# A change to a kernel

A Trainium2 kernel in Tile. Each change is traced through the code before it is run; then its result is given, and at the end why.

## The inputs

From the reference program:

~~~python
D_MODEL = 1024
BATCH = 1
SEQ = 2048
DEPTH = 1
GLA_HEADS = 4
GLA_VAL_WIDTH = D_MODEL // 2
GLA_DV = GLA_VAL_WIDTH // GLA_HEADS
GLA_DK = GLA_DV // 2
GLA_KEY_WIDTH = GLA_HEADS * GLA_DK
GLA_GATE_RANK = 16
GLA_TAU = 16.0
GLA_CHUNK = 64
ATT_WIDTH = D_MODEL - GLA_VAL_WIDTH
ATT_HEAD_DIM = 64
ATT_HEADS = ATT_WIDTH // ATT_HEAD_DIM
ROT_DIM = ATT_HEAD_DIM // 4
ROPE_THETA = 500000.0
DILATED_PATTERNS = ((128, 1), (512, 4), (2048, 16))
MIX_WIDTH = GLA_VAL_WIDTH + ATT_WIDTH
IN_WIDTH = 2 * GLA_KEY_WIDTH + 2 * GLA_VAL_WIDTH + 2 * GLA_GATE_RANK + 3 * ATT_WIDTH
MOE_GROUPS = 4
MOE_EXPERTS_PER_GROUP = 8
MOE_N_EXPERTS = MOE_GROUPS * MOE_EXPERTS_PER_GROUP
MOE_TOP_K = 2
MOE_D_FF = D_MODEL // 2
MOE_BLOCK = 128
EPS = 1e-6
NEG_INF = -1e30
kernel_name = 'hybrid_gla_dilated_attn_hier_moe'
_drawn_inputs = setup_inputs
def setup_inputs(seed: int = 0) -> dict:
    key = jax.random.key(seed)
    ks = jax.random.split(key, 18)
    def nrm(k, shape, scale):
        return jax.random.normal(k, shape, jnp.float32) * scale
    return {
        'x': nrm(ks[0], (BATCH, SEQ, D_MODEL), 1.0),
        'norm1_w': 1.0 + nrm(ks[1], (DEPTH, D_MODEL), 0.02),
        'w_in': nrm(ks[2], (DEPTH, D_MODEL, IN_WIDTH), D_MODEL ** -0.5),
        'gla_fwd_gate_w': nrm(ks[3], (DEPTH, GLA_GATE_RANK, GLA_KEY_WIDTH), GLA_GATE_RANK ** -0.5),
        'gla_fwd_gate_b': nrm(ks[4], (DEPTH, GLA_KEY_WIDTH), 0.1),
        'gla_bwd_gate_w': nrm(ks[5], (DEPTH, GLA_GATE_RANK, GLA_KEY_WIDTH), GLA_GATE_RANK ** -0.5),
        'gla_bwd_gate_b': nrm(ks[6], (DEPTH, GLA_KEY_WIDTH), 0.1),
        'gla_norm_w': 1.0 + nrm(ks[7], (DEPTH, GLA_DV), 0.02),
        'w_out': nrm(ks[8], (DEPTH, MIX_WIDTH, D_MODEL), MIX_WIDTH ** -0.5),
        'norm2_w': 1.0 + nrm(ks[9], (DEPTH, D_MODEL), 0.02),
        'router_group_w': nrm(ks[10], (DEPTH, D_MODEL, MOE_GROUPS), D_MODEL ** -0.5),
        'router_group_b': nrm(ks[11], (DEPTH, MOE_GROUPS), 0.01),
        'router_expert_w': nrm(ks[12], (DEPTH, MOE_GROUPS, D_MODEL, MOE_EXPERTS_PER_GROUP), D_MODEL ** -0.5),
        'router_expert_b': nrm(ks[13], (DEPTH, MOE_GROUPS, MOE_EXPERTS_PER_GROUP), 0.01),
        'expert_w_gate': nrm(ks[14], (DEPTH, MOE_N_EXPERTS, D_MODEL, MOE_D_FF), D_MODEL ** -0.5),
        'expert_w_up': nrm(ks[15], (DEPTH, MOE_N_EXPERTS, D_MODEL, MOE_D_FF), D_MODEL ** -0.5),
        'expert_w_down': nrm(ks[16], (DEPTH, MOE_N_EXPERTS, MOE_D_FF, D_MODEL), MOE_D_FF ** -0.5),
        'final_norm_w': 1.0 + nrm(ks[17], (D_MODEL,), 0.02),
    }
def setup_inputs(seed=0):
    import zlib
    import numpy as np
    out = dict(_drawn_inputs(seed))
    spreads = {}
    factors = {'router_group_b': 4.781, 'router_expert_b': 3.526, 'final_norm_w': 2.877}
    for name, (base, spread) in spreads.items():
        noise = np.random.default_rng([zlib.crc32(name.encode()), seed]).standard_normal(out[name].shape)
        drawn = base * np.exp(spread * noise) if base else spread * noise
        out[name] = __import__('jax').numpy.asarray(drawn.astype(out[name].dtype))
    for name, factor in factors.items():
        out[name] = (out[name] * factor).astype(out[name].dtype)
    return out
~~~

## The kernel

This version passes the check below. Parts that the changes do not touch are left out, as marked.

~~~python
import math
from contextlib import ExitStack
from itertools import zip_longest
import numpy as np
import concourse.bass as bass
import concourse.tile as tile
from concourse import mybir
from concourse.bass import ds
from concourse.masks import make_identity
from concourse._compat import with_exitstack
F32 = mybir.dt.float32
F32R = mybir.dt.float32r
# ... lines 13 to 19 left out
PSUM = bass.MemoryType.PSUM
DRAM = bass.MemoryType.DRAM
P = 128
S = 2048
D = 1024
KD = D // P
NQ = 4
TQ = S // NQ
# ... lines 28 to 30 left out
NWIDE = 16
# ... lines 32 to 46 left out
MAN = {mybir.EngineType.PE, mybir.EngineType.Activation, mybir.EngineType.DVE}
FDVE = (1, 3, 6, 8, 11, 13, 15)
WRB = 3
PRE_AT = 8
EARLY = {1: 13, 2: 13, 3: 15}
# ... lines 52 to 58 stand in the diff
    return ap.bitcast(F32)
def host_constants():
    t = np.arange(S, dtype=np.float32)
    inv = np.float32(500000.0) ** (-(np.arange(0, 16, 2, dtype=np.float32) / np.float32(16)))
    ang = t[:, None] * inv.astype(np.float32)[None, :]
    cos, sin = np.cos(ang).T.astype(np.float32), np.sin(ang).T.astype(np.float32)
    one, zero = np.ones((48, S), np.float32), np.zeros((48, S), np.float32)
    ropec = np.tile(np.concatenate([cos, cos, one], 0), (2, 1))
# ... lines 67 to 70 left out
    amask = np.concatenate(mid + [band(np.arange(128), np.arange(128))], 1)
    import ml_dtypes
    return {"ropec": np.ascontiguousarray(ropec), "ropes": np.ascontiguousarray(ropes),
            "amask": amask.astype(ml_dtypes.bfloat16)}
@with_exitstack
def tile_trunk(ctx, tc, x, norm1_w, w_in, gfw, gfb, gbw, gbb, gnw, w_out, norm2_w, rgw, rgb, rew, reb,
               ewg, ewu, ewd, fnw, ropec, ropes, amask, out):
    nc = tc.nc
    V, A, G, T, SY = nc.vector, nc.scalar, nc.gpsimd, nc.tensor, nc.sync
    dr = ctx.enter_context(tc.tile_pool(name="dr", bufs=1, space=DRAM))
# ... lines 81 to 87 stand in the diff
    ggS = scratch("gg", (S, 512))
# ... lines 89 to 95 stand in the diff
    uS2 = scratch("u2", (S, D))
    xS = scratch("xlist", (2, NE))
    cp = ctx.enter_context(tc.tile_pool(name="cp", bufs=1, reuse_waits="tile"))
    ident = cp.tile([P, P], F32, name="ident")
    make_identity(nc, ident)
    mhalf = cp.tile([P, 16], F32, name="mhalf")
# ... lines 102 to 107 left out
    def load_twice(eng, dst, src):
        for e in range(2):
            eng.dma_start(dst[64 * e:64 * e + 64], src)
    ident_swap = [(i + 8) % 16 if i < 16 else i for i in range(32)]
    def split(dst_hi, dst_lo, src, low=None):
        A.copy(dst_hi, src)
        (low or V).tensor_tensor(dst_lo, src, f32(dst_hi), op=ALU.subtract)
    def w_stat(pm, u, w, m0, m, cuts=1):
        ps = pm.tile([P, 512], F32, name="psm")
        (uh, ul), (wh, wl) = u, w
        for c in range(cuts):
            ts = slice(512 // cuts * c, 512 // cuts * (c + 1))
# ... lines 120 to 124 left out
    def x_stat(pm, u, w, i, n):
        ps = pm.tile([P, 512], F32, name="psm")
        (uh, ul), (wh, wl) = u, w
        sl = slice(i * P, (i + 1) * P)
        for k in range(KD):
            T.matmul(ps[:, :n], uh[:, k, sl], wh[:, k, :n], start=(k == 0), stop=False)
# ... lines 131 to 138 stand in the diff
        if p == 2:
            return (lambda t: t[:, b::16]), (lambda t: duo(t, b)), am[:, 768:896], 0
        st, c, j, nj = (1, 0, b, 16) if p == 0 else (4, *divmod(b, 4), 4)
        k0 = min(max(P * j - 64, 0), P * nj - 256)
# ... lines 143 to 171 stand in the diff
        wr = ca.enter_context(tc.tile_pool(name="wr", bufs=WRB, reuse_waits="tile"))
        pm = ca.enter_context(tc.tile_pool(name="pm", bufs=4, space=PSUM, reuse_waits="tile"))
        pool_w = {}
        def load_w(pool, c0, n, low=None):
            wh = pool.tile([P, KD, pool_w[pool]], F32R, name="wh")[:, :, :n]
            wl = pool.tile([P, KD, pool_w[pool]], F32R, name="wl")[:, :, :n]
            for k in range(0, KD, 2):
                raw = wr.tile([P, 2, 288], F32, name="wraw")[:, :, :n]
                SY.dma_start(raw, winr[:, k:k + 2, c0:c0 + n])
                split(wh[:, k:k + 2], wl[:, k:k + 2], raw, low)
            return wh, wl
        with ExitStack() as c1:
            wa = c1.enter_context(tc.tile_pool(name="wa", bufs=4, reuse_waits="tile"))
            ev = c1.enter_context(tc.tile_pool(name="ev", bufs=2, reuse_waits="tile"))
            xp = c1.enter_context(tc.tile_pool(name="xp", bufs=2, reuse_waits="tile"))
            sm = c1.enter_context(tc.tile_pool(name="sm", bufs=4, reuse_waits="tile"))
            pt = c1.enter_context(tc.tile_pool(name="pt", bufs=2, space=PSUM, reuse_waits="tile"))
# ... lines 189 to 193 left out
            def norm_tile(q, i):
                if i == 0:
                    U[q] = [up[q % 2].tile([P, KD, TQ], F32R, name=n) for n in ("uhi", "ulo")]
                xt = XT.pop((q, i))
                xs = xp.tile([P, D], F32, name="xs")
                ss = sm.tile([P, 1], F32, name="ss")
                A.activation(xs, xt, AF.Square, accum_out=ss)
# ... lines 201 to 205 left out
            def turn_tile(q, i, xs):
                uhi, ulo = U[q]
                for hf in range(2):
                    ps = pt.tile([P, 4, P], F32, name="pst")
                    for j in range(4):
                        k = 4 * hf + j
                        T.transpose(ps[:, j, :], xs[:, k * P:(k + 1) * P], ident)
                    split(uhi[:, 4 * hf:4 * hf + 4, i * P:(i + 1) * P], ulo[:, 4 * hf:4 * hf + 4, i * P:(i + 1) * P], ps)
# ... lines 214 to 216 left out
            def att_pair(q, u, w, m, name, j, cs, sn):
                dh, dl = (qS[:, 64:128], qS[:, 0:64]) if name == "q" else (khS, klS)
# ... lines 219 to 224 left out
                V.tensor_tensor(ra, ps, cs, op=ALU.mult)
                G.tensor_tensor(rb, rb, sn, op=ALU.mult)
                V.tensor_tensor(ra, ra, rb, op=ALU.add)
                split(hi, lo, ra)
                for src, dst in ((f32(hi), dh), (f32(lo), dl)):
                    for e in range(2):
                        G.dma_start(dst[2 * j + e, :, q * TQ:(q + 1) * TQ], src[64 * e:64 * e + 64])
            def rope_load(q):
                ct = [ev.tile([P, 512], F32, name=n) for n in ("cs", "sn")]
                for t, src in zip(ct, (ropec, ropes)):
# ... lines 235 to 241 stand in the diff
                x_load(0, i)
            xs = norm_tile(0, 0)
            for i in range(4):
                if i == 0:
                    wq.append(load_w(wa, C_AQ, 256, G))
# ... lines 247 to 251 left out
            for q in range(NQ):
                cs, sn = rope_load(q)
                xs = None
                for n in range(8):
                    if len(wq) < 4 and n % 2 == 0:
                        wq.append(load_w(wa, (C_AQ, C_AQ, C_AK, C_AK)[n // 2 + 1] + 256 * ((n // 2 + 1) % 2), 256))
# ... lines 258 to 261 left out
                        else:
                            turn_tile(q + 1, n // 2, xs)
                    att_pair(q, U[q], wq[n // 2], n % 2, "qk"[n // 4], n % 4, cs, sn)
        cg = ctx.enter_context(ExitStack())
        gr = cg.enter_context(tc.tile_pool(name="gr", bufs=1, side="right", reuse_waits="tile"))
# ... lines 267 to 272 stand in the diff
            V.memset(raw, 0.0)
            for i in range(0, 96, 32):
                SY.dma_start(raw[i:i + 16, :, 0:64], gfw[0].rearrange("r (g d) -> r g d", g=4))
                SY.dma_start(raw[i + 16:i + 32, :, 64:128], gbw[0].rearrange("r (g d) -> r g d", g=4))
            A.copy(w2, raw)
            V.tensor_tensor(w2[32:64], raw[32:64], f32(w2[32:64]), op=ALU.subtract)
# ... lines 279 to 283 left out
        def quarters():
            return [slice(512 * c, 512 * c + 512) for c in range(4)]
        def gla_decay(g, pS):
            tab = gr.tile([P, 2 * S], F32, name="tab")
            ta, tb = tab[:, 0:S], tab[:, S:2 * S]
            for sl in quarters():
                lr = gr.tile([96, 512], F32R, name="lr", bufs=2)
                G.dma_start(lr, lrS[:, sl])
                ps = pS.tile([P, 512], F32, name="psg")
                T.matmul(ps, w2[:, g, :], lr, start=True, stop=True)
                A.activation(ta[:, sl], ps, AF.Abs, bias=gb[:, g:g + 1])
                V.tensor_scalar(tb[:, sl], ps, gb[:, g:g + 1], 0.0, op0=ALU.add, op1=ALU.min)
                yield
            for f, kw in ((AF.Exp, {"scale": -1.0}), (AF.Ln, {"bias": 1.0})):
                for hf in range(2):
                    hs = slice(1024 * hf, 1024 * hf + 1024)
                    A.activation(ta[:, hs], ta[:, hs], f, **kw)
                    if f == AF.Exp:
                        yield
            dec = gr.tile([P, 32], F32, name="dec", bufs=2)
            e3 = tb.rearrange("p (n t) -> p n t", t=64)
            blocks = lambda t: t.rearrange("p (n t) -> p n t", t=64)
            for sl in quarters():
                G.tensor_tensor(tb[:, sl], tb[:, sl], ta[:, sl], op=ALU.subtract)
                yield
                for r, o in ((slice(0, 64), slice(None)), (slice(64, 128), slice(None, None, -1))):
                    V.tensor_tensor_scan(ta[r, sl][:, o], rm[r, o], tb[r, sl][:, o], 0.0,
                                         op0=ALU.mult, op1=ALU.add)
                A.activation(tb[:, sl], ta[:, sl], AF.Exp, scale=1.0 / 16)
                A.activation(ta[:, sl], ta[:, sl], AF.Exp, scale=-1.0 / 16)
                yield
# ... lines 315 to 317 left out
        with ExitStack() as c2:
            wp = c2.enter_context(tc.tile_pool(name="wp", bufs=2, reuse_waits="tile"))
            ev = c2.enter_context(tc.tile_pool(name="ev2", bufs=2, reuse_waits="tile"))
            lp = c2.enter_context(tc.tile_pool(name="lp", bufs=1, reuse_waits="tile"))
# ... lines 322 to 325 left out
            def load_quarter(q):
                uhi, ulo = [up[1 - q].tile([P, KD, TQ], F32R, name=n) for n in ("uhi", "ulo")]
                for k in range(0, KD, 2):
                    for t, src in ((uhi, uS[0]), (ulo, uS[1])):
                        coming.append((t[:, k:k + 2].rearrange("p k t -> p (k t)"), src[q][:, k * TQ:(k + 2) * TQ]))
# ... lines 331 to 336 left out
            def low_rank(q, lt):
                ps = pg1.tile([P, 512], F32, name="psg")
                for i in range(4):
                    T.transpose(ps[0:32, P * i:P * i + P], lt[:, i], ident)
                hi, lo = [ev.tile([P, 512], F32, name="ef")[0:32] for _ in range(2)]
                A.copy(hi.bitcast(F32R), ps[0:32])
                V.tensor_tensor(lo, ps[0:32], hi, op=ALU.subtract)
                for i, t in enumerate((hi, hi, lo)):
                    G.dma_start(lrS[32 * i:32 * i + 32, q * TQ:(q + 1) * TQ], t)
            def tok_group(q, u, w, dst, d0, n):
                e = ev.tile([P, 4, 256], F32, name="et")
                if n > 256:
                    lt = ev.tile([P, 4, 32], F32, name="el", bufs=1)
                for i in range(4):
                    ps = x_stat(pm, u, w, i, n)
                    if n > 256:
                        V.tensor_copy(lt[:, i], ps[:, 256:n])
# ... lines 354 to 359 left out
                if dst is ggS:
                    A.activation(e, e, AF.Silu)
                    eb = e.rearrange("p i (g n) -> p (i g) n", n=P)
                    G.tensor_tensor(eb, eb, nw2[:, None, :].to_broadcast([P, 8, P]), op=ALU.mult)
                    pump(6)
                if n > 256:
                    low_rank(q, lt)
                t0 = q * TQ
                G.dma_start(dst[t0:t0 + TQ, d0:d0 + 256].rearrange("(i p) n -> p i n", p=P), e)
            pa = c2.enter_context(tc.tile_pool(name="pa", bufs=2, reuse_waits="tile"))
            sp = c2.enter_context(tc.tile_pool(name="sp", bufs=4, reuse_waits="tile"))
            pS = c2.enter_context(tc.tile_pool(name="pS", bufs=3, space=PSUM, reuse_waits="tile"))
            MX = {}
            KK = [pa.tile([P, 2, S], F32R, name=f"kk{i}", bufs=1) for i in range(2)]
            for t in KK:
                G.memset(f32(t)[0:64, 1], 0.0)
            def maxima_load(h):
                aq = pa.tile([P, S], F32R, name="aq")
                kk = KK[h % 2]
                G.dma_start(aq, qS[h, 0:128])
                load_twice(G, kk[:, 0], khS[h])
                G.dma_start(kk[64:128, 1], klS[h])
                MX[h] = aq, kk
            def maxima(h):
                aq, kk = MX.pop(h)
                for p in range(3):
                    for b0 in range(0, 16, 2):
                        if p == 0 and b0 == 4 and h < 7:
                            maxima_load(h + 1)
                        ps = pS.tile([P, 512], F32, name="psS")
                        for i in range(2):
                            qa, ka, _, _ = block(p, b0 + i)
                            o = ps[:, i * 256:i * 256 + 256]
                            if p == 2:
                                T.matmul(o, qa(aq), kk[:, :, b0 + i::16], start=True, stop=True)
                            else:
                                T.matmul(o, qa(aq), ka(kk[:, 0]), start=True, stop=False)
                                T.matmul(o, qa(aq), ka(kk[:, 1]), start=False, stop=True)
                        for i in range(2):
                            o, n = ps[:, i * 256:i * 256 + 256], P if p == 2 else 256
                            ma = block(p, b0 + i)[2]
                            st = sp.tile([P, 256], F32, name="st")
                            col = p * 128 + h * 16 + b0 + i
# ... lines 403 to 410 stand in the diff
                    yield from maxima(h)
            work1 = all_maxima()
            decay_constants()
            pg1 = c2.enter_context(tc.tile_pool(name="pg1", bufs=1, space=PSUM, reuse_waits="tile"))
            decay0 = gla_decay(0, pg1)
            def pump(n):
                for _ in range(n):
# ... lines 418 to 424 left out
            nxt = load_w(wp, *jobs[0][1:3])
            for n, (q, c0, nc_, dst, d0) in enumerate(jobs):
                w = nxt
                if nc_ > 256 and q in (3, 1):
                    U[q // 2] = load_quarter(q // 2)
# ... lines 430 to 436 stand in the diff
                    nxt = load_w(wp, *jobs[n + 1][1:3])
                if d0 is None:
                    for m in range(2):
                        feat_group(q, U[q], w, 128 * m, 128, dst, 128 * m)
                        pump(3)
                else:
                    tok_group(q, U[q], w, dst, d0, nc_)
                if q == 0 and nc_ == 256:
                    for _ in range(3):
                        next(decay0, None)
            for _ in decay0:
# ... lines 448 to 452 left out
    with ExitStack() as cb:
        vp = cb.enter_context(tc.tile_pool(name="vp", bufs=3, reuse_waits="tile"))
        pp = cb.enter_context(tc.tile_pool(name="pp", bufs=PPB, reuse_waits="tile"))
        gp = cb.enter_context(tc.tile_pool(name="gp", bufs=1, reuse_waits="tile"))
        gs = cb.enter_context(tc.tile_pool(name="gs", bufs=2, reuse_waits="tile"))
        psS = cb.enter_context(tc.tile_pool(name="psS", bufs=PSS, space=PSUM, reuse_waits="tile"))
        psO = cb.enter_context(tc.tile_pool(name="psO", bufs=PSO, space=PSUM, reuse_waits="tile"))
        psG = cb.enter_context(tc.tile_pool(name="psG", bufs=PSG, space=PSUM, reuse_waits="tile"))
        BB = [[pb[e].tile([P, S], F32R, name=n) for n in ("bq", "bk")] for e in range(2)]
# ... lines 462 to 473 stand in the diff
            vt = vp.tile([P, 16, 64], F32, name="vt")
            cols = slice(64 * h, 64 * h + 64)
            if p == 0:
                SY.dma_start(vt, vS[:, cols].rearrange("(b p) n -> p b n", p=P))
            elif p == 1:
# ... lines 479 to 483 left out
        def wout_load(k):
            raw = vp.tile([P, D], F32, name="vt")
            SY.dma_start(raw, w_out[0, k * P:(k + 1) * P, :])
            t = pb[k // 4].tile([P, 2, D], F32R, name=("aq", "ak", "bq", "bk")[k % 4])
            A.copy(t[:, 0], raw)
            (G if k < 4 else V).tensor_tensor(t[:, 1], raw, f32(t[:, 0]), op=ALU.subtract)
            WO.append(t)
# ... lines 491 to 498 stand in the diff
                    yield h, 0, (b, b + 8)
                for b in range(8):
                    yield h, 1, (b, b + 8)
                for c in (0, 4, 1, 5, 2, 6, 3, 7):
                    yield h, 2, (c, c + 8)
        def att_scores(h, p, blocks):
            if h not in ATT:
                ATT[h] = att_load(h)
            aq, ak, bq, bk = ATT[h]
            ps = psS.tile([P, 512], F32, name="psS")
            pt = pp.tile([P, 512], F32, name="pt")
            sv, pv = [t.rearrange("p (e n) -> p e n", n=256) for t in (ps, pt)]
            m = [block(p, b)[2] for b in blocks]
            n, o = (P, P * (blocks[0] % 2)) if p == 2 else (256, 0)
            mask = lambda e, k: m[e][:, None, :].to_broadcast([P, k, n])
            if p or blocks[0] not in (0, 7):
                ATT["last"] = T.matmul(sv[:, :, o:o + n], identb, mask(0, 2), start=True, stop=False, skip_group_check=True)
            else:
                for e in range(2):
                    ATT["last"] = T.matmul(sv[:, e:e + 1, o:o + n], identb, mask(e, 1), start=(e == 0), stop=False, skip_group_check=True)
            for e, b in enumerate(blocks):
                ks, qs, _, _ = block(p, b)
                T.matmul(sv[:, e], ks(ak), qs(aq), start=False, stop=False, skip_group_check=True)
                T.matmul(sv[:, e], ks(bk), qs(bq), start=False, stop=True, skip_group_check=True)
            if p < 2:
                z = 16 >> 2 * p
                A.activation(pv.rearrange("p e (z l) -> p e l z", z=z), sv.rearrange("p e (l z) -> p e l z", z=z), AF.Exp, scale=0.125)
            else:
                A.activation(pv[:, :, 0:n], sv[:, :, o:o + n], AF.Exp, scale=0.125)
            return pt
        def att_values(h, p, blocks, pts):
            if (h, p) not in VAL:
# ... lines 531 to 545 stand in the diff
                cs = lambda k: slice(None) if p == 0 else slice(b // 4, 4 * k, 4)
                for m in range(2):
                    x, y = max(l0, 64 * m), min(l0 + n, 64 * m + 64)
                    if x < y:
# ... lines 550 to 580 stand in the diff
        def attention():
            steps = list(att_steps())
            pend = []
            LAG = ATT_LAG
            for t in range(len(steps) + LAG):
                if t < len(steps):
                    h, p, blocks = steps[t]
                    pend.append((h, p, blocks, att_scores(h, p, blocks)))
# ... lines 589 to 598 left out
                yield
                if t >= LAG:
                    h, p, blocks, pt = pend.pop(0)
                    if p < 2:
                        att_values(h, p, blocks, [pt])
                    elif t % 2 == LAG % 2:
                        ATT["even"] = blocks, pt
                    else:
                        b1, p1 = ATT.pop("even")
                        att_values(h, p, b1 + blocks, [p1, pt])
                    if (t - LAG) % 24 == 23:
                        att_out(h)
            for k in range(4, 8):
                wout_load(k)
                yield
        tri = gp.tile([P, 64], I8, name="tri")
        V.memset(tri, 1)
        for e, cmul, step in ((0, -1, 1), (1, 1, -1)):
            r = slice(64 * e, 64 * e + 64)
# ... lines 618 to 620 left out
        for i in range(2):
            t = gp.tile([P, 8, 64], F32, name=f"atb{i}")
            V.memset(t, 0.0)
            atb.append(t)
        mine = gp.tile([P, 2], F32, name="mine")
        V.memset(mine, 0.0)
        for e in range(2):
            r = slice(64 * e, 64 * e + 64)
            V.memset(mine[r, e:e + 1], 1.0)
        GL, GV = {}, {}
        def gla_load(g):
            rows = slice(64 * g, 64 * g + 64)
            GL[g] = qd, ki = [gp.tile([P, S], F32, name=n, bufs=2) for n in ("qd", "ki")]
# ... lines 634 to 638 left out
        def gla_values(g, i):
            GV[g][i] = v = gp.tile([P, 8, P], F32, name=f"gv{i}", bufs=2 if i in (0, 3) else 1)
# ... lines 641 to 643 left out
        def gla_prep(g):
            tab, dec = GD[g]
            ta, tb = tab[:, 0:S], tab[:, S:2 * S]
            qd, ki = GL[g]
            yield
            for i4 in range(4):
# ... lines 650 to 652 left out
                G.tensor_tensor(ke, kv, dec[:, 8 * i4:8 * i4 + 8, None].to_broadcast([P, 8, 64]), op=ALU.mult)
                V.scalar_tensor_tensor(qd[:, sl], qd[:, sl], 0.125, tb[:, sl], op0=ALU.mult, op1=ALU.mult)
                yield
            keT = [t.rearrange("p (i n) -> p i n", n=P) for t in (tb, ta)]
            for i4 in range(4):
                ps = psG.tile([P, 4, P], F32, name="psg")
                for i in range(4):
                    ii = 4 * i4 + i
                    T.transpose(ps[:, i, :], ta[:, ii * P:(ii + 1) * P], ident)
                A.activation(keT[0][:, 4 * i4:4 * i4 + 4], ps, AF.Identity, scale=mine[:, 0:1])
                V.tensor_scalar(keT[1][:, 4 * i4:4 * i4 + 4], ps, mine[:, 1:2], None, op0=ALU.mult)
                yield
            GD[g] = qd, ki, keT, dec
        def gla_scan(g):
            qd, ki, keT, dec = GD[g]
            cols = slice(128 * g, 128 * g + 128)
            v = GV[g]
            ss = gp.tile([P, 32, P], F32, name="ss")
# ... lines 671 to 673 left out
            for n8 in range(0, 31, GC):
# ... lines 675 to 687 left out
                yield
            GD[g] = qd, ki, v, ss
        def gla_out(g):
            qd, ki, v, ss = GD.pop(g)
            cols = slice(128 * g, 128 * g + 128)
            def scores(i4):
                sc = psG.tile([P, 8, 64], F32, name="psg")
                for n in range(8):
                    nn = 8 * i4 + n
                    for r in (slice(0, 64), slice(64, 128)):
                        T.matmul(sc[r, n], ki[r, 64 * nn:64 * nn + 64], qd[r, 64 * nn:64 * nn + 64],
                                 start=True, stop=True, skip_group_check=True)
                V.copy_predicated(atb[i4 % 2], tri[:, None, :].to_broadcast([P, 8, 64]), sc)
                return atb[i4 % 2]
            def values(i4, at):
                vi = v[i4]
                po = psG.tile([P, 4, P], F32, name="psg")
                for i in range(4):
                    for a in range(2):
                        for ci in range(2):
# ... lines 708 to 710 left out
                            T.matmul(po[64 * ci:64 * ci + 64, i, :], w, x, start=(a == 0), stop=(a == 1),
                                     skip_group_check=True)
                oe = gs.tile([P, 4, P], F32, name="oe")
                A.copy(oe, po)
                if i4 in (1, 2) and g < 3:
                    gla_values(g + 1, i4)
                return oe
            def gate_load(i4):
                sg = gs.tile([P, 4, P], F32, name="sg")
                SY.dma_start(sg, ggS[512 * i4:512 * i4 + 512, cols].rearrange("(i p) n -> p i n", p=P))
                return sg
            def gated(oe, sg):
                vr = gs.tile([P, 4], F32, name="vr")
                o2 = gs.tile([P, P], F32, name="o2", bufs=1)
                for i in range(4):
                    A.activation(o2, oe[:, i], AF.Square, accum_out=vr[:, i:i + 1])
# ... lines 727 to 729 left out
            def scaled(oe, vr, sg):
                for i in range(4):
                    V.scalar_tensor_tensor(oe[:, i], oe[:, i], vr[:, i:i + 1], sg[:, i], op0=ALU.mult, op1=ALU.mult)
            as_ = scores(0)
            yield
            done = None
            for i4 in range(4):
                sg = gate_load(i4)
                nxt = scores(i4 + 1) if i4 < 3 else None
                yield
                oe = values(i4, as_)
# ... lines 741 to 743 left out
                yield
                vr = gated(oe, sg)
                scaled(oe, vr, sg)
                done = glaS[512 * i4:512 * i4 + 512, cols].rearrange("(i p) n -> p i n", p=P), oe
                yield
            A.dma_start(*done)
        def both(a, b):
            live = [a, b]
            while live:
                for x in list(live):
                    try:
                        next(x)
                        yield
                    except StopIteration:
                        live.remove(x)
        def gla_ready(g):
            if g < 4:
                if g:
                    yield from gla_decay(g, psG)
                yield from gla_prep(g)
        def all_gla():
# ... lines 765 to 767 left out
            for _ in range(GLA_WAIT):
                yield
            yield from gla_ready(0)
            for g in range(4):
                yield from gla_scan(g)
                if g < 3:
                    gla_load(g + 1)
                yield from both(gla_out(g), gla_ready(g + 1))
# ... lines 776 to 786 stand in the diff
                next(work2, None)
                cred -= 1
        for _ in work2:
            pass
    cg.close()
    dp = ctx.enter_context(tc.tile_pool(name="dp", bufs=1, side="right", reuse_waits="tile"))
    iota32 = dp.tile([P, NE], F32, name="iota32")
    G.iota(iota32, pattern=[[1, NE]], base=0, channel_multiplier=0, allow_small_or_imprecise_dtypes=True)
    iotar = dp.tile([P, ROWS], F32, name="iotar")
    G.iota(iotar, pattern=[[1, ROWS]], base=0, channel_multiplier=0, allow_small_or_imprecise_dtypes=True)
    tok1 = dp.tile([P, 16], F32, name="tok1")
    G.iota(tok1, pattern=[[P, 16]], base=1, channel_multiplier=1, allow_small_or_imprecise_dtypes=True)
# ... lines 799 to 818 left out
    for w in wide:
        seq.append(w)
        if w not in close:
            seq.append(narrow.pop(0))
    seq += range(NE - NLAST, NE)
    todo = []
    for n, r in enumerate(seq):
# ... lines 826 to 831 left out
    RAW, CH, DL, regs, used = {}, {}, {}, {}, set()
# ... lines 833 to 837 left out
    def raw_load(i):
# ... lines 839 to 841 left out
        part = lambda w: w[0][ds(regs[r], 1) if r >= NFIX else slice(r, r + 1)].rearrange("o (c k p) f -> p (o c) k f", p=P, k=2)[:, c]
        raw = RAW[i] = raw_slot(i % NRAW)
        if kind == "up":
            one = SY.dma_start(raw[:, 0:2], part(ewg))
            DL[i] = SY.dma_start(raw[:, 2:4], part(ewu)).ins
        else:
            one = SY.dma_start(raw.rearrange("p (k n) f -> p k (n f)", k=2), part(ewd))
            DL[i] = one.ins
        if i >= NRAW:
            tc.add_manual_dep(one.ins, DL[i - (LQ if i > NRAW + LEAD or i < NRAW + 2 else LQ0)].name, mybir.DependencyInfo(mybir.DependencyClass.Sync, mybir.DependencyReason.DATA))
# ... lines 852 to 855 left out
    def parts(i, high, low=None):
# ... lines 857 to 860 left out
        def lower():
            low.tensor_tensor(lo, raw, f32(hi), op=ALU.subtract)
# ... lines 863 to 865 left out
    with ExitStack() as cc:
        wo = cc.enter_context(tc.tile_pool(name="wo", bufs=1, reuse_waits="tile"))
        mp = cc.enter_context(tc.tile_pool(name="mp", bufs=2, reuse_waits="tile"))
        rs_ = cc.enter_context(tc.tile_pool(name="rs", bufs=2, reuse_waits="tile"))
        pco = cc.enter_context(tc.tile_pool(name="pco", bufs=4, space=PSUM, reuse_waits="tile"))
# ... lines 871 to 877 left out
        V.tensor_tensor(pick, ident[:, 0:36], ident[:, 64:100], op=ALU.add)
# ... lines 879 to 886 left out
        G.affine_select(out=upper, in_=upper, pattern=[[1, P]], compare_op=ALU.is_gt, fill=0.0, base=0,
                        channel_multiplier=-1)
# ... lines 889 to 895 left out
        G.iota(eint, pattern=[[0, 1]], base=0, channel_multiplier=1)
        kint = wo.tile([P, 1], I32, name="kint")
        V.tensor_scalar(kint, eint, 5, 1, op0=ALU.arith_shift_right, op1=ALU.bitwise_and)
        V.tensor_scalar(eint, eint, 31, None, op0=ALU.bitwise_and)
# ... lines 900 to 904 left out
        V.tensor_scalar(first, ecol, float(NFIX), 2e6, op0=ALU.is_lt, op1=ALU.mult)
        V.tensor_tensor(first, first, ecol, op=ALU.subtract)
# ... lines 907 to 912 left out
        V.memset(lg[:, :, 4:8], -3e38)
# ... lines 914 to 916 left out
        def mix_load(i):
# ... lines 918 to 927 left out
            for j in range(4):
                T.transpose(ps[:, j, :], gl[:, j * P:(j + 1) * P], ident)
            split(mh[:, 0:4], ml[:, 0:4], ps)
            split(mh[:, 4:8], ml[:, 4:8], at)
            C[i] = (xt, mh, ml)
        def mix_out(i):
            t0 = i * P
            xt, mh, ml = C.pop(i)
            po = [pco.tile([P, 512], F32, name="po") for _ in range(2)]
            for k in range(KD):
                for n in range(2):
                    T.matmul(po[n], mh[:, k], WO[k][:, 0, 512 * n:512 * n + 512], start=(k == 0), stop=False)
# ... lines 940 to 969 left out
        def route(i):
            uT, sq = C.pop(i)
            pr = pcr.tile([P, 512], F32, name="pr")
            for k in range(KD):
                T.matmul(pr[64 * (k % 2):64 * (k % 2) + 64, P:2 * P], wr[:, k], uT[:, k], start=(k < 2), stop=(k >= KD - 2),
                         skip_group_check=True)
            lt = rs_.tile([P, P], F32, name="lt")
# ... lines 977 to 1015 left out
        def place(i):
# ... lines 1017 to 1021 left out
            for kk in range(2):
                a_ = 2 * i + kk
                jk = rs_.tile([P, NE], F32, name="jk")
                V.scalar_tensor_tensor(jk, pk[:, 32 * kk:32 * kk + 32], 1.0, oh[:, a_], op0=ALU.mult, op1=ALU.mult,
                                       accum_out=pos[:, a_:a_ + 1])
# ... lines 1027 to 1071 left out
        for e, ps in ((0, pi), (1, pw)):
# ... lines 1073 to 1093 left out
    with ExitStack() as ce:
# ... lines 1095 to 1098 left out
        pg = ce.enter_context(tc.tile_pool(name="pg", bufs=6, space=PSUM, reuse_waits="tile"))
        po_ = ce.enter_context(tc.tile_pool(name="po_", bufs=1, space=PSUM, reuse_waits="tile"))
        ptp = ce.enter_context(tc.tile_pool(name="ptp", bufs=1, space=PSUM, reuse_waits="tile"))
        XT, XW, XG, UP, HM, HW, DN = {}, {}, {}, {}, {}, {}, {}
# ... lines 1103 to 1138 left out
        def up(r, c):
            xh, xl = XT[r]
            if c == 0:
                UP[r] = [pg.tile([P, 512], F32, name="pg") for _ in range(2)]
                UP[r].append(po_.tile([P, 512], F32, name="po") if r < NWIDE else None)
# ... lines 1144 to 1199 left out
        def down(r, c, beside=False):
            hh, hl, ww, yp = DN[r]
            if c == 0:
                yp += [pg.tile([P, 512], F32, name="pg") for _ in range(2)]
                if ww is not None:
                    yp.append(pg.tile([P, 512], F32, name="pg") if beside else po_.tile([P, 512], F32, name="po"))
# ... lines 1206 to 1231 left out
        def down_out_side(r):
            _, _, ww, yp = DN.pop(r)
# ... lines 1234 to 1239 left out
            for n in range(2):
                cs = slice(512 * n, 512 * n + 512)
# ... lines 1242 to 1279 left out
            V.scalar_tensor_tensor(t["ps"], iota32, 128.0, t["ps"], op0=ALU.mult, op1=ALU.add)
# ... lines 1281 to 1363 left out
        G.iota(iotaf, pattern=[[1, D]], base=0, channel_multiplier=0, allow_small_or_imprecise_dtypes=True)
# ... lines 1365 to 1483 left out
def kernel(**inputs):
# ... lines 1485 to 1489 left out
    for name, a in given:
        a = np.ascontiguousarray(a)
        arrays[f"in_{name}_dram"] = a
        args.append(nc.dram_tensor(f"in_{name}_dram", a.shape, mybir.dt.from_np(a.dtype), kind="ExternalInput").ap())
    args.append(nc.dram_tensor("out_0_dram", (1, S, D), F32, kind="ExternalOutput").ap())
# ... lines 1495 to 1498 left out
~~~

## The check

Each version is built for the chip and then run in the instruction-level simulator with its race detector on. The run must end, and the outputs must be finite and agree with the reference within bounds. A version can fail by a data race, a semaphore race, a deadlock, NaN or inf, wrong values, a read of memory that it has not written, or a refusal by the build. The simulator fills memory that was never written with NaN and refuses most reads of bytes that still belong to an earlier tile. Tile gives a tile its slot at its first write; tiles of one tag take their slots in the order in which the code first writes them, while other ready work may be reordered; a deadlock over slots is found when the kernel is built.

## Change 1, to the kernel above

~~~diff
--- before.py
+++ after.py
@@ -52,7 +52,7 @@
 EARLY_LOW = {1: 14, 2: 15, 3: 15}
 NRAW, NSPL, CRAW = 8, 4, 6
 PPB = 5
-PSS, PSO, PSG = 3, 1, 2
+PSS, PSO, PSG = 4, 1, 2
 C_GQ, C_GK, C_GV, C_GG, C_LR = 0, 256, 512, 1024, 1536
 C_AQ, C_AK, C_AV = 1568, 2080, 2592
 def f32(ap):
@@ -81,7 +81,7 @@
     def scratch(name, shape, dt=F32):
         return dr.tile(list(shape), dt, name="s_" + name)
     uS = [scratch("uhi", (NQ - 2, P, KD * TQ)), scratch("ulo", (NQ - 2, P, KD * TQ))]
-    qS = scratch("q", (8, 129, S))
+    qS = scratch("q", (8, 130, S))
     khS, klS = scratch("khi", (8, 64, S)), scratch("klo", (8, 64, S))
     vS = scratch("v", (S, 512))
     gvS = scratch("gv", (S, 512))
@@ -89,7 +89,7 @@
     gqS = scratch("gq", (256, S))
     gkS = scratch("gk", (256, S))
     lrS = scratch("lr", (96, S))
-    maxS = scratch("max", (3, 8, S))
+    lseS = scratch("lse", (3, 8, S))
     attS = scratch("att", (512, S))
     glaS = scratch("gla", (S, 512))
     hS = scratch("h", (S, D))
@@ -131,8 +131,6 @@
             T.matmul(ps[:, :n], uh[:, k, sl], wl[:, k, :n], start=False, stop=False)
             T.matmul(ps[:, :n], ul[:, k, sl], wh[:, k, :n], start=False, stop=(k == KD - 1))
         return ps
-    nm = cp.tile([P, 384], F32, name="nm")
-    am = cp.tile([P, 896], BF16, name="am")
     def duo(t, c):
         return t.rearrange("p (l c) -> p c l", c=16)[:, c - c % 2:c - c % 2 + 2, :]
     def block(p, b):
@@ -143,29 +141,45 @@
         v = (P * j - k0) // 64
         return (lambda t: t[:, c::st][:, P * j:P * j + P]), (lambda t: t[:, c::st][:, k0:k0 + 256]), \
             am[:, 256 * v:256 * v + 256], k0 * st // 16
-    def joint_max(half, pS, tiles):
+    def joint_lse(half, pS, tiles):
         hs = slice(4 * half, 4 * half + 4)
+        three = lambda t: t[0:64, 0:384].rearrange("q (a t) -> q a t", a=3)
+        V_l = tiles(0)[:, 0:192].rearrange("p (a c) -> p a c", a=3)
+        mine = lambda t: t.rearrange("p (a c) -> p a c", a=3)[:, :, 64 * half:64 * half + 64]
+        A.activation(V_l, mine(zt), AF.Ln)
+        V.tensor_tensor(V_l, V_l, mine(nm), op=ALU.subtract)
         ps = pS.tile([P, 512], F32, name="psS")
         for p in range(3):
-            T.transpose(ps[0:64, p * P:p * P + P], nm[:, p * P + 64 * half:p * P + 64 * half + 64], ident)
-        lt = tiles(0)[0:64, 0:384].rearrange("q (a t) -> q a t", a=3)
+            T.transpose(ps[0:64, p * P:p * P + P], V_l[:, p], ident)
+        lt = three(tiles(1))
         V.tensor_copy(lt, ps[0:64, 0:3 * P].rearrange("q (a t) -> q a t", a=3))
         for p in range(3):
-            SY.dma_start(maxS[p, hs].rearrange("h (b t) -> (h b) t", b=16), lt[:, p])
+            SY.dma_start(lseS[p, hs].rearrange("h (b t) -> (h b) t", b=16), lt[:, p])
         yield
-        R, R2 = [tiles(n)[0:64, 0:384].rearrange("q (a t) -> q a t", a=3) for n in (1, 0)]
-        SY.dma_start(R[:, 0, :], maxS[0, hs].rearrange("h (s t) -> (h s) t", s=16))
+        R, R2 = [three(tiles(n)) for n in (2, 1)]
+        SY.dma_start(R[:, 0, :], lseS[0, hs].rearrange("h (s t) -> (h s) t", s=16))
         for h in range(4):
             for p, c in ((1, 4), (2, 16)):
                 SY.dma_start(R2[16 * h:16 * h + 16, p - 1, :].rearrange("s (c l) -> s c l", c=c),
-                             maxS[p, 4 * half + h].rearrange("(c s l) -> s c l", c=c, s=16))
+                             lseS[p, 4 * half + h].rearrange("(c s l) -> s c l", c=c, s=16))
         yield
         for p, c in ((1, 4), (2, 16)):
-            V.tensor_tensor(R[:, 0, :].rearrange("p (l c) -> p l c", c=c), R[:, 0, :].rearrange("p (l c) -> p l c", c=c),
-                            R2[:, p - 1, :].rearrange("p (c l) -> p l c", c=c), op=ALU.min)
-        mr = tiles(2)[0:64, 0:P].bitcast(F32R)
-        V.tensor_copy(mr, R[:, 0])
-        SY.dma_start(qS[hs, 128].rearrange("h (s t) -> h s t", s=16), f32(mr))
+            V.tensor_copy(R[:, p, :].rearrange("p (l c) -> p l c", c=c),
+                          R2[:, p - 1, :].rearrange("p (c l) -> p l c", c=c))
+        M, Z, Lh, Ll = [tiles(3)[0:64, P * n:P * n + P] for n in range(4)] if half else [tiles(3 + n)[0:64] for n in range(4)]
+        V.tensor_tensor(M, R[:, 0], R[:, 1], op=ALU.max)
+        V.tensor_tensor(M, M, R[:, 2], op=ALU.max)
+        V.tensor_tensor(R, R, M[:, None, :].to_broadcast([64, 3, P]), op=ALU.subtract)
+        A.activation(R, R, AF.Exp)
+        V.tensor_tensor(Z, R[:, 0], R[:, 1], op=ALU.add)
+        V.tensor_tensor(Z, Z, R[:, 2], op=ALU.add)
+        yield
+        A.activation(Z, Z, AF.Ln)
+        V.tensor_tensor(Z, Z, M, op=ALU.add)
+        V.tensor_scalar(Z, Z, -8.0, None, op0=ALU.mult)
+        split(Lh.bitcast(F32R), Ll.bitcast(F32R), Z)
+        for i, t in ((0, Lh), (1, Ll)):
+            SY.dma_start(qS[hs, 128 + i].rearrange("h (s t) -> h s t", s=16), t)
         yield
     with ExitStack() as ca:
         up = [ca.enter_context(tc.tile_pool(name=n, bufs=1, reuse_waits="tile")) for n in ("up0", "up1")]
@@ -235,7 +249,6 @@
                     SY.dma_start(t, src[:, q * TQ:(q + 1) * TQ])
                 return ct
             A.dma_start(n1b, row_bcast(norm1_w, D))
-            A.dma_start(am, amask)
             wq = []
             pool_w[wa] = 256
             for i in range(2):
@@ -267,6 +280,9 @@
         w2 = gr.tile([96, 4, P], F32R, name="w2")
         gb = gr.tile([P, 4], F32, name="gb")
         rm = gr.tile([P, 512], BF16, name="rm")
+        nm, zt = [gr.tile([P, 384], F32, name=n) for n in ("nm", "zt")]
+        am = gr.tile([P, 896], BF16, name="am")
+        A.dma_start(am, amask)
         GD = {}
         def decay_constants():
             raw = gr.tile([P, 2 * S], F32, name="tab")[0:96, 0:512].rearrange("r (g d) -> r g d", g=4)
@@ -403,8 +419,11 @@
                             if p == 2:
                                 V.tensor_tensor(st[:, :n], o[:, 0:n], ma, op=ALU.add)
                                 o, ma = o[:, n:2 * n], st[:, :n]
-                            V.tensor_tensor_reduce(st[:, :n], o, ma, scale=-1.0, scalar=3e38, op0=ALU.add, op1=ALU.min,
+                            V.tensor_tensor_reduce(st[:, :n], o, ma, scale=-0.125, scalar=3e38, op0=ALU.add, op1=ALU.min,
                                                    accum_out=nm[:, col:col + 1])
+                            je = sp.tile([P, 256], BF16, name="je", bufs=2)
+                            A.activation(je[:, :n], st[:, :n], AF.Exp, bias=nm[:, col:col + 1], scale=-1.0,
+                                         accum_out=zt[:, col:col + 1])
                         yield
             def all_maxima():
                 for h in range(8):
@@ -430,7 +449,7 @@
                 for _ in range(min(2, len(coming))):
                     G.dma_start(*coming.pop(0))
                 if nc_ > 256 and q == 1:
-                    lse = joint_max(0, pS, lambda n: lp.tile([P, 512 if n < 2 else P], F32, name=("lt", "R", "mr")[n]))
+                    lse = joint_lse(0, pS, lambda n: lp.tile([P, (192, 384, 384, P)[min(n, 3)]], F32, name=f"lse{n}"))
                 if q == 1 and n % 2 == 0:
                     next(lse, None)
                 if n + 1 < len(jobs):
@@ -462,12 +481,12 @@
         for bq, bk in BB:
             for t, one in ((bq, 0.0), (bk, 1.0)):
                 G.memset(f32(t)[0:64], 0.0)
-                V.memset(f32(t)[0:1], one)
+                V.memset(f32(t)[0:2], one)
         def att_load(h):
             aq, ak = [pb[h % 2].tile([P, S], F32R, name=n) for n in ("aq", "ak")]
             bq, bk = BB[h % 2]
             load_twice(SY, f32(ak), khS[h])
-            for t, src in ((aq, qS[h, 0:128]), (bk[64:128], klS[h]), (bq[64:128], qS[h, 64:128]), (bq[0:1], qS[h, 128:129])):
+            for t, src in ((aq, qS[h, 0:128]), (bk[64:128], klS[h]), (bq[64:128], qS[h, 64:128]), (bq[0:2], qS[h, 128:130])):
                 SY.dma_start(f32(t), src)
             return aq, ak, bq, bk
         def val_load(h, p):
@@ -491,8 +510,6 @@
         ATT, VAL, OUTS = {}, {}, {}
         identb = gp.tile([P, P], BF16, name="identb")
         V.tensor_copy(identb, ident)
-        ones32 = gp.tile([P, 32], F32, name="ones32")
-        V.memset(ones32, 1.0)
         def att_steps():
             for h in range(8):
                 for b in range(8):
@@ -531,15 +548,12 @@
                 VAL[h, p] = val_load(h, p)
             vt = VAL[h, p]
             if h not in OUTS:
-                OUTS[h] = psO.tile([P, 2, 512], F32, name="pso"), psO.tile([P, 512], F32, name="psz"), set()
-            po, pz, begun = OUTS[h]
+                OUTS[h] = psO.tile([P, 2, 512], F32, name="pso"), set()
+            po, begun = OUTS[h]
             po = po.rearrange("p m (c l) -> p m c l", c=8)
-            pz = pz.rearrange("p (c l) -> p c l", c=4)
-            val, tot = [], []
+            val = []
             for e, b in enumerate(blocks):
                 if p == 2:
-                    src = pts[e // 2][:, 256 * (e % 2):256 * (e % 2) + P]
-                    tot.append((b // 4, (b % 4,), src))
                     continue
                 l0, src = block(p, b)[3], pts[0][:, 256 * e:256 * e + 256]
                 n = 16 if p == 0 else 64
@@ -550,31 +564,16 @@
                         for hf in range(2):
                             val.append((hf, b, (m, cs(2), slice(x - 64 * m, y - 64 * m)),
                                         src[:, P * hf:P * hf + P].rearrange("p (c l) -> p c l", l=n)[:, :, x - l0:y - l0]))
-                for a in range(4):
-                    tot.append((a, (cs(1) if p == 0 else b // 4, slice(l0, l0 + n)), src[:, 64 * a:64 * a + 64]))
             if p == 2:
-                val = [(b // 8, b, (m, b % 8), tot[e][2][:, 64 * m:64 * m + 64]) for m in range(2) for e, b in enumerate(blocks)]
+                val = [(b // 8, b, (m, b % 8), pts[e // 2][:, 256 * (e % 2) + 64 * m:256 * (e % 2) + 64 * m + 64]) for m in range(2) for e, b in enumerate(blocks)]
             for hf, b, d, src in val:
                 T.matmul(po[64 * hf:64 * hf + 64][(slice(None),) + d], vt[:, b], src, start=(d[0], hf) not in begun, stop=True,
                          skip_group_check=True)
                 begun.add((d[0], hf))
-            for a, d, src in tot:
-                T.matmul(pz[32 * a:32 * a + 32][(slice(None),) + d], ones32, src, start=a not in begun, stop=True,
-                         skip_group_check=True)
-                begun.add(a)
         def att_out(h):
-            po, pz, _ = OUTS.pop(h)
-            E = G if h < 7 else V
-            rz = vp.tile([P, 512], F32, name="rz", bufs=1)
+            po, _ = OUTS.pop(h)
             acc = vp.tile([P, 2, 512], F32, name="acc", bufs=1)
             A.copy(acc.rearrange("p a (c m l) -> p m a c l", m=2, l=64), po.rearrange("p m (a c l) -> p m a c l", a=2, l=64))
-            V.reciprocal(rz, pz)
-            for a in range(2):
-                rr = vp.tile([P, 512], F32, name="rr", bufs=1)
-                for hf in range(2):
-                    for f in range(2):
-                        E.tensor_copy(rr[64 * hf + 32 * f:64 * hf + 32 * f + 32], rz[64 * hf + 32 * a:64 * hf + 32 * a + 32])
-                E.tensor_tensor(acc[:, a], acc[:, a], rr, op=ALU.mult)
             for hf in range(2):
                 SY.dma_start(attS[64 * h:64 * h + 64, 1024 * hf:1024 * hf + 1024],
                              acc[64 * hf:64 * hf + 64].rearrange("p a n -> p (a n)"))
@@ -776,11 +775,12 @@
         ATT[0] = att_load(0)
         VAL[0, 0] = val_load(0, 0)
         work2 = all_gla()
-        work3 = joint_max(1, psS, lambda n: gs.tile([P, P], F32, name="o2", bufs=1) if n == 2
-                          else gs.tile([P, 4, P], F32, name=("oe", "sg")[n]).rearrange("p i n -> p (i n)"))
+        lz = gp.tile([P, 192], F32, name="lz")
+        work3 = joint_lse(1, psS, lambda n: gs.tile([P, 4, P], F32, name=(None, "oe", "sg", "sg")[n]).rearrange("p i n -> p (i n)")
+                          if n else lz)
         cred = 0.0
         for n, _ in enumerate(attention()):
-            if n in (2, 8, 20):
+            if n in (2, 8, 14, 20):
                 next(work3, None)
             cred += GLA_RATE
             while cred >= 1:
~~~

### Trace

1. The hunks in order, without judgement:
 - `PSS` 3→4, the psS PSUM ring in the attention phase.
 - `qS` goes from 129 to 130 rows.
 - `maxS` becomes `lseS`, same shape.
 - `nm` and `am` leave pool `cp`.
 - `joint_max` becomes `joint_lse`, with four yields instead of three and tile indices up to 6 (half 0) or 3 (half 1).
 - The early `A.dma_start(am, amask)` goes; `nm`, `zt` and `am` are made in `gr`, with the `am` load there.
 - `maxima` scales by -0.125 and adds an Exp into `je` (tag je, bufs 2) with `accum_out` into `zt`.
 - The half 0 call uses tags `lse0`..`lse6` in `lp`.
 - The memset and `bq` load cover rows 0:2.
 - `ones32`, `psz`, `pz`, `tot`, `rz` and `rr` go.
 - `work3` uses `lz` and the tags `oe` and `sg` of `gs`, and is advanced at n = 2, 8, 14, 20.

2. PSUM in the attention phase. Before: psS 3 banks, pso 2 (`[P, 2, 512]` F32 is 4 KiB), psz 1, psg 2, which is 8. After: 4 + 2 + 2 = 8. The Trainium skill gives 8 banks per partition, so the freed psz bank pays for the new psS slot.

3. Are the moved names written before they are read? `block` takes `am` by closure and is called in `maxima`, `att_scores` and `att_values`, all after `A.dma_start(am, amask)` in `gr`. `cg.close()` comes after the loop over `attention()` and the drain of `work2`, so `nm`, `zt` and `am` outlive their readers.

4. Arithmetic in `maxima`. After the reduce, `st` = -(s)/8 and `nm` = min of that = -max/8. The Exp has scale -1 and bias `nm`, giving exp(s/8 - max/8), and `accum_out` sums that along the free dim into `zt`. For p = 2, `st` first holds the half sum and is then overwritten in place by the reduce, with the same index in as out. `je` is BF16, but the ScalarE accumulator adds fp32 results. Then Ln(`zt`) - `nm` is ln z + max/8, the log-sum-exp. The columns for half 0 are 0..63 of each 128, which are heads 0 to 3 by `col = p * 128 + h * 16 + b0 + i`. The values agree.

5. Use of the result. Rows 128 and 129 hold the high and low parts of -8·lse. `bq[0:2]` takes them and `bk[0:2]` is 1.0, so the score gains -8·lse and Exp with 0.125 gives normalised weights. That justifies dropping `pz` and the reciprocal. `bq` rows 0:2 are written by `qS[h, 128:130]` on each load. The maths closes.

6. Tiles of half 0. `tiles(0)` is lse0 (192 columns), `tiles(1)` lse1 for `lt`, `tiles(2)` lse2 for `R`, `tiles(1)` again for `R2`, then `[tiles(3 + n)[0:64] for n in range(4)]` gives lse3, lse4, lse5, lse6. `lp` has bufs=1. `R2` waits for `lt`, whose last readers are the stores to `lseS`; these depend on nothing of `R2`. Each of the other tags holds one tile, so no slot cycle arises. The job list is left out, so whether four `next(lse)` calls occur with q == 1 cannot be read directly.

7. Space in the first phase. The known growth there is `zt` 1536, `je` 2×512 = 1024, and `lp` from 2048+2048+512 = 4608 to 768+1536+1536+4·512 = 5888, so 3840 bytes in all. Parts of the pools are left out, so a total cannot be formed. In the attention phase `rz`, `rr` and `ones32` leave 4224 bytes, against `lz` 768 and `zt` 1536.

8. Tiles of half 1. The lambda is `gs.tile([P, 4, P], F32, name=(None, "oe", "sg", "sg")[n])... if n else lz`. Every call with n = 1, 2 or 3 makes a new tile. `gs` has `bufs=2`, and neither `oe` nor `sg` overrides it, so tag sg owns two slots.
 - `V_l` is `lz`.
 - `lt` is an oe tile.
 - `R, R2 = [three(tiles(n)) for n in (2, 1)]`: `R` is an sg tile, `R2` a second oe tile.
 - `M, Z, Lh, Ll = [tiles(3)[0:64, P * n:P * n + P] for n in range(4)] if half else ...`. Is this one sg tile cut in four? The slices P·n suggest it: 512 columns, four pieces of 128. But the call `tiles(3)` stands inside the comprehension's element expression, so it is evaluated for each n. Four separate sg tiles result, each used in one 128-column piece only.

9. The slots of sg through the third segment, reached at n = 14.
 - Segment 2 (n = 8): the DMA into `R[:, 0, :]` is the first write of `R`. `R` takes one sg slot.
 - Segment 3: `V.tensor_tensor(M, R[:, 0], R[:, 1], op=ALU.max)` is the first write of `M`. If the other slot holds an earlier `gate_load` tile, that one ends with `scaled` and frees it. `M` takes the second slot.
 - `V.tensor_tensor(Z, R[:, 0], R[:, 1], op=ALU.add)` is the first write of `Z`, a third sg tile. It needs the slot of `R` or of `M`.
 - `R` is released after its last accessor, `V.tensor_tensor(Z, Z, R[:, 2], op=ALU.add)`, which needs `Z` to exist; the first write of `Z` itself reads `R` too.
 - `M` is released after its last accessor, `V.tensor_tensor(Z, Z, M, op=ALU.add)` in segment 4, which reads `Z`.
 So both slots are held by tiles whose releases wait for `Z`, and `Z` waits for either slot.

10. Can anything break the cycle? Reordering cannot: both last accesses read `Z`, a true data dependence. `gate_load` tiles only add demand on the same two slots. The oe ring holds `lt` then `R2` and lends nothing to sg. Even past `Z`, `Lh` and `Ll` would want two more slots while `Z` lives.

11. Weighing. The expected arithmetic, the PSUM count and the lifetimes of `nm`, `zt` and `am` hold on the printed lines. The fault certain on every schedule is the sg ring: five tiles from `joint_lse(1)` over two slots, with `R`, `M` and `Z` needed at once. A deadlock over slots is found when the kernel is built, before any value is computed. The space total of the first phase remains an open but lesser risk. The forecast is a deadlock.

Verdict before the run: it deadlocks (chance of passing: 4 in 100).

### Result

The version deadlocked.

~~~text
DeadlockException: Deadlock detected!
Tile sg_8559 (needed by I-8566, InstTensorTensor from kernel.py::174) is waiting for a slot of tag 'sg' (without tag= or offset=, a tile's tag is its name) of pool 'gs' (bufs=2); all of that tag's slots are held by sg_8446, sg_8558.
Tile gv0_11171 (needed by I-11172, InstDMACopy from kernel.py::641) is waiting for a slot of tag 'gv0' (without tag= or offset=, a tile's tag is its name) of pool 'gp' (bufs=2); all of that tag's slots are held by gv0_10021, gv0_8896.
Tile lr_10194 (needed by I-10195, InstDMACopy from kernel.py::307) is waiting for a slot of tag 'lr' (without tag= or offset=, a tile's tag is its name) of pool 'gr' (bufs=2); all of that tag's slots are held by lr_10079, lr_10132.
Tile gv1_10326 (needed by I-10327, InstDMACopy from kernel.py::641) is waiting for a slot of tag 'gv1' (without tag= or offset=, a tile's tag is its name) of pool 'gp' (bufs=1); all of that tag's slots are held by gv1_9193.
Tile ki_11166 (needed by I-11167, InstDMACopy from kernel.py::110) is waiting for a slot of tag 'ki' (without tag= or offset=, a tile's tag is its name) of pool 'gp' (bufs=2); all of that tag's slots are held by ki_10016, ki_8891.
Tile oe_9357 (needed by I-9358, InstTensorCopy from kernel.py::713) is waiting for a slot of tag 'oe' (without tag= or offset=, a tile's tag is its name) of pool 'gs' (bufs=2); all of that tag's slots are held by oe_9051, oe_9191.
Tile gv2_10484 (needed by I-10485, InstDMACopy from kernel.py::641) is waiting for a slot of tag 'gv2' (without tag= or offset=, a tile's tag is its name) of pool 'gp' (bufs=1); all of that tag's slots are held by gv2_9359.
Tile ss_10902 (needed by I-10903, InstMemset from kernel.py::670) is waiting for a slot of tag 'ss' (without tag= or offset=, a tile's tag is its name) of pool 'gp' (bufs=1); all of that tag's slots are held by ss_9769.
[cut]
~~~

## Trying a fix

Steps 8 to 10 found this: sg_8559, needed by I-8566 at line 174, is `Z`; sg_8558 is `M` and sg_8446 `R`. One repair is to call `tiles(3)` once for half 1 and slice it four times; half 0 keeps its separate tags. The message is cut.

~~~diff
--- before.py
+++ after.py
@@ -167,5 +167,6 @@
             V.tensor_copy(R[:, p, :].rearrange("p (l c) -> p l c", c=c),
                           R2[:, p - 1, :].rearrange("p (c l) -> p l c", c=c))
-        M, Z, Lh, Ll = [tiles(3)[0:64, P * n:P * n + P] for n in range(4)] if half else [tiles(3 + n)[0:64] for n in range(4)]
+        four = tiles(3) if half else None
+        M, Z, Lh, Ll = [four[0:64, P * n:P * n + P] if half else tiles(3 + n)[0:64] for n in range(4)]
         V.tensor_tensor(M, R[:, 0], R[:, 1], op=ALU.max)
         V.tensor_tensor(M, M, R[:, 2], op=ALU.max)
~~~

`M`, `Z`, `Lh` and `Ll` become disjoint 128-column pieces of one 512-column tile, so half 1 asks for two sg tiles, `R` and this one. A `gate_load` tile between them ends with its own `scaled`, which waits for neither. No bytes are added. What stays open is the first phase's space and whether the left-out job list gives four `next(lse)` calls; a pass is more likely than not. Chance of passing: 77 in 100.

The patched version passed the check.

The pass confirms that two `sg` tiles, `R` and the shared one, are enough for half 1, and that the first phase's space and the left-out job list did not stop this version. It does not test the patched version on a chip. The patch cures the fault for the check. It gives up no part of the change and adds no bytes. No second printed place shows the slip.

## Why change 1 failed

The message shows a tile that waits because every slot of its tag is held; the release that it waits for follows the last accessor of a tile that holds one. Before the change `joint_max` took one `sg` tile, for `R`, and put its last result in `o2`, so none of its `sg` tiles waited for another. Likely the other tiles in the message are stalled behind this one.

On a chip. The build stops while the instructions are being ordered, so no program exists and nothing reaches a chip.

The trace in hindsight. The forecast of a deadlock was right, and steps 8 to 10 decided it. Recounted, the 8 PSUM banks, the 3840 bytes of growth and the 4224 bytes freed hold. Steps 6 and 7 left two doubts to lines left out, the job list and the pool totals. The patched version keeps the `next(lse, None)` calls and the same `lp` tiles, 768 + 1536 + 1536 + 4·512 = 5888 bytes, and it passed, so neither doubt was a fault for the check.

To carry over. When a change obtains scratch through a function that makes a tile, count how often a comprehension evaluates that call, and compare the tiles of one tag alive together with its `bufs`. Slicing the call's result inside the comprehension does not share one tile.
